# A change to a kernel

A Trainium2 kernel in raw Bass. Each change is traced through the code before it is run; then its result is given, and at the end why.

## The inputs

From the reference program:

~~~python
D_MODEL = 1024
BATCH = 1
SEQ = 512
DEPTH = 2
MEM_LEN = 256
N_EVEN = (DEPTH + 1) // 2
N_ODD = DEPTH // 2
NORM_EPS = 1e-6
RW_HEAD_DIM = 64
RW_DIM = D_MODEL // 2
RW_HEADS = RW_DIM // RW_HEAD_DIM
RW_DECAY_RANK = 64
RW_A_RANK = 64
RW_GATE_RANK = 128
RW_GN_EPS = 64e-5
RW_PROJ = 3 * RW_DIM + RW_DECAY_RANK + RW_A_RANK + RW_GATE_RANK
SSD_HEAD_DIM = 64
SSD_DIM = D_MODEL // 2
SSD_HEADS = SSD_DIM // SSD_HEAD_DIM
SSD_GROUPS = 2
SSD_STATE = 128
SSD_CONV = 3
SSD_CHUNK = 128
SSD_CONV_DIM = SSD_DIM + 2 * SSD_GROUPS * SSD_STATE
SSD_PROJ = SSD_DIM + SSD_CONV_DIM + SSD_HEADS
AB_PROJ = RW_PROJ + SSD_PROJ
AB_OUT = RW_DIM + SSD_DIM
HG_HEADS = 8
HG_KEY_DIM = 128
HG_VAL_DIM = D_MODEL // HG_HEADS
HG_KEY_WIDTH = HG_HEADS * HG_KEY_DIM
HG_VAL_WIDTH = HG_HEADS * HG_VAL_DIM
HG_CHUNK = 64
HG_PROJ = 3 * HG_KEY_WIDTH + 2 * HG_VAL_WIDTH
XA_HEADS = 4
XA_HEAD_DIM = D_MODEL // XA_HEADS
FFN_DIM = ((8 * D_MODEL + 3 * 256 - 1) // (3 * 256)) * 256
~~~

The reference program's inputs, by name, type and shape:

~~~text
x: float32 [1, 512, 1024]
mem: float32 [1, 256, 1024]
mix_norm: float32 [2, 1024]
ab_w_in: float32 [1, 1024, 3336]
ab_w_out: float32 [1, 1024, 1024]
rw_mu: float32 [1, 1792]
rw_w0: float32 [1, 2, 512]
rw_w2: float32 [1, 2, 64, 512]
rw_a0: float32 [1, 512]
rw_a2: float32 [1, 64, 512]
rw_g2: float32 [1, 128, 512]
rw_k_k: float32 [1, 512]
rw_k_a: float32 [1, 512]
rw_r_k: float32 [1, 8, 64]
rw_gn_w: float32 [1, 512]
rw_gn_b: float32 [1, 512]
ssd_conv_w: float32 [1, 3, 1024]
ssd_conv_b: float32 [1, 1024]
ssd_dt_bias: float32 [1, 2, 8]
ssd_a_log: float32 [1, 2, 8]
ssd_d: float32 [1, 8]
ssd_norm_w: float32 [1, 512]
hg_w_in: float32 [1, 1024, 5120]
hg_w_out: float32 [1, 1024, 1024]
hg_norm_w: float32 [1, 1024]
hg_lb: float32 [2, 1024]
xa_norm: float32 [2, 1024]
mem_norm: float32 [2, 1024]
xa_wq: float32 [2, 1024, 1024]
xa_wkv: float32 [2, 1024, 2048]
xa_wo: float32 [2, 1024, 1024]
ffn_norm: float32 [2, 1024]
ffn_w_in: float32 [2, 1024, 5632]
ffn_w_out: float32 [2, 2816, 1024]
final_norm: float32 [1024]
~~~

## The kernel

This version passes the check below. Parts that the changes do not touch are left out, as marked.

~~~python
from contextlib import ExitStack
import numpy as np
import concourse.bass as bass
from concourse import mybir
F32 = mybir.dt.float32
F32R = mybir.dt.float32r
U32 = mybir.dt.uint32
ALU = mybir.AluOpType
ACT = mybir.ActivationFunctionType
AXX = mybir.AxisListType.X
P = 128
D, T, MEM = 1024, 512, 256
KD = D // P
NC = T // P
HD = 64
# ... lines 16 to 18 left out
XS0, B0, C0, Z0, REV0 = 14, 18, 20, 22, 26
# ... lines 20 to 28 left out
    at, n = {}, 0
# ... lines 30 to 33 left out
        at[name] = n
# ... lines 35 to 39 left out
class Steps:
    def __init__(self, sem, names):
        self.opened = names[0] == "^"
        self.sem, self.names, self.next = sem, list(names[self.opened:]), 0
        self.value = {n: j + 1 for j, n in enumerate(self.names)}
        assert len(self.value) == len(self.names), "step names repeat"
    def one(self, name):
        assert self.names[self.next % len(self.names)] == name, (self.names[self.next % len(self.names)], name)
        self.next += 1
        return 1
    def at(self, name, i=0):
        return i * len(self.names) + (self.value[name] + self.opened)
    def passes(self, i):
        assert self.opened
        return i * len(self.names) + 1
class Ring:
    def __init__(self, slots, sems):
        self.slots, self.sems, self.base = slots, sems, [0, 0]
# ... lines 58 to 63 left out
    def at(self, u, n):
        return n * 16 + (self.base[u] + 16)
    def used(self, u, n):
# ... lines 67 to 71 left out
def fori(engine, n0, n1):
    return engine.Fori(n0, n1)
def build_program(nc, dram, out_d, scratch_d):
    ctx = ExitStack()
    with ctx:
        def sb(name, words):
            return ctx.enter_context(nc.sbuf_tensor(name, [P, words], F32))[:, :]
        banks = [ctx.enter_context(nc.psum_tensor(f"bank{i}", [P, 512], F32))[:, :] for i in range(8)]
# ... lines 80 to 93 left out
        def table(name, width=P, at=0):
            return tab[:, TAB[name] + at:TAB[name] + at + width]
        ident, ones, blk = table("ident"), table("ones"), table("blk")
        def col(name, j=0, n=1):
            return cols[:, COL[name] + j:COL[name] + j + n]
        def chunk(ap, c):
            return ap[:, c * P:(c + 1) * P]
# ... lines 101 to 106 left out
        def hold(engine, name):
            engine.sem_inc(held[name], 1)
# ... lines 109 to 112 left out
                def _(pool):
                    for s in taken:
                        pool.sem_clear(s)
# ... lines 116 to 118 left out
        def steps(**named):
            sems = {n: nc.alloc_semaphore(name=n) for n in named}
            taken.extend(sems.values())
            return [Steps(sems[n], v) for n, v in named.items()]
        def area(scope, name, words):
            return scope.enter_context(nc.sbuf_tensor(name, [P, words], F32))[:, :]
        def halves(scope, name, tiles, n=T):
# ... lines 126 to 219 left out
                def one(i, emptied):
                    for p in range(self.parts):
                        pe.wait_ge(self.lo_s.sem, self.lo_s.at(f"lo{p}", i))
                        if emptied and p % self.cuts == 0:
                            emptied(p // self.cuts, i - 1)
                        ready = self.ready if emptied is None and p == 0 else None
                        self.products(pe, p, p // self.cuts, ready).then_inc(self.pe_s.sem, self.pe_s.one(f"tile{p}"))
# ... lines 227 to 256 left out
        class NormSource:
            def __init__(self, scope, name, src, rhs, gain, width=T, room=None):
                self.src, self.rhs, self.gain, self.width = src, rhs, gain, width
                room = area(scope, name + "_norm", 5 * width) if room is None else room
# ... lines 261 to 295 left out
            def vector(self, dve):
                a_s, pe_s, v_s, g_s = self.a_s, self.pe_s, self.v_s, self.g_s
# ... lines 298 to 327 left out
                    def _(sp):
                        pr.sync(sp, following)
                    @block.tensor
                    def _(pe):
                        if source:
                            source.tensor(pe)
                        pr.tensor(pe, (pr.passes - 1, lambda u, i: pe.wait_ge(emptied_by.sem, emptied_by.at(f"{reader}{u}", i))))
                    @block.scalar
                    def _(act):
                        pr.first_hi(act)
                        if source:
                            source.scalar(act)
                        pr.scalar(act, (pr.passes, scalar and (
                            lambda i, u: scalar(act, i, u).then_inc(a_s.sem, a_s.one(f"a{u}")))))
                    @block.vector
                    def _(dve):
                        pr.first_lo(dve)
                        if source:
                            source.vector(dve)
                        pr.vector(dve, (pr.passes, vector and (
                            lambda i, u: vector(dve, i, u).then_inc(v_s.sem, v_s.one(f"v{u}")))))
                    @block.gpsimd
                    def _(pool):
                        if source:
                            source.gpsimd(pool)
                pr.end()
        def add_to_residual(scope, name, w, rhs, following, source=None, **shape):
            def add(dve, i, u):
# ... lines 356 to 359 left out
        proj = area(mixer0, "proj0", REV0 * T + 8 * T)
# ... lines 361 to 374 left out
        def rwkv_ssd_projection(outer):
            work = area(outer, "ab_work", 5160)
# ... lines 377 to 385 left out
            with ExitStack() as scope:
# ... lines 387 to 393 left out
                g_s, = steps(ab_reverse=["^", "fwd0", "rev0", "fwd1", "rev1"])
# ... lines 395 to 399 left out
                with nc.Block() as block:
                    @block.sync
                    def _(sp):
                        pr.sync(sp, None)
                        sp.wait_ge(dtv_s.sem, dtv_s.at("cum1"))
                        sp.dma_start(scratch_d.rearrange("(d h t) -> h d t", d=2, h=8),
                                     cum.rearrange("h (d t) -> h d t", d=2)).then_inc(stored_cum, 16)
                        sp.wait_ge(stored_cum, 16)
# ... lines 408 to 446 left out
                    def _(dve):
# ... lines 448 to 453 left out
                        for u in range(2):
                            dve.memset(raw[u][:, 0:1], 0.0).then_inc(set_s.sem, set_s.one(f"zero{2 * u}"))
                            dve.memset(raw[u][:, 513:514], 0.0).then_inc(set_s.sem, set_s.one(f"zero{2 * u + 1}"))
                        dve.tensor_scalar(mu_half, col("mu", 0, 14), 0.5, None, ALU.mult).then_inc(set_s.sem, set_s.one("half"))
                        dve.tensor_scalar(mu_rest, col("mu", 0, 14), -1.0, 1.0, ALU.mult, ALU.add).then_inc(set_s.sem, set_s.one("rest"))
                        dve.wait_ge(set_s.sem, set_s.at("rest"))
                        def rwkv_tile(i, u):
                            j = i * 2 + u
                            half = mu_half[:, bass.ds(j, 1)]
                            dve.wait_ge(act_s.sem, act_s.at(f"raw{u}", i))
                            dve.tensor_scalar(t1[u], raw[u][:, 1:513], mu_rest[:, bass.ds(j, 1)], None,
                                              ALU.mult).then_inc(v_s.sem, v_s.one(f"mid{u}"))
                            dve.wait_ge(v_s.sem, v_s.at(f"mid{u}", i))
                            dve.scalar_tensor_tensor(t2[u], raw[u][:, 0:512], half, t1[u],
                                                     ALU.mult, ALU.add).then_inc(v_s.sem, v_s.one(f"left{u}"))
                            dve.wait_ge(v_s.sem, v_s.at(f"left{u}", i))
                            dve.scalar_tensor_tensor(proj[:, bass.ds(i * (2 * T) + u * T, T)],
                                                     raw[u][:, 2:514], half, t2[u], ALU.mult, ALU.add).then_inc(v_s.sem, v_s.one(f"right{u}"))
                        def conv_tile(i, u):
                            def tap(n):
                                return cols[:, bass.ds(i * 8 + (COL["taps"] + 4 * u + n - 8 * nrw), 1)]
# ... lines 475 to 477 left out
                            dve.tensor_scalar(t1[u], raw[u][:, 1:513], tap(1), tap(3), ALU.mult, ALU.add).then_inc(vc_s.sem, vc_s.one(f"mid{u}"))
                            dve.wait_ge(vc_s.sem, vc_s.at(f"mid{u}", i0))
                            dve.scalar_tensor_tensor(t2[u], raw[u][:, 0:512], tap(0), t1[u],
                                                     ALU.mult, ALU.add).then_inc(vc_s.sem, vc_s.one(f"left{u}"))
                            dve.wait_ge(vc_s.sem, vc_s.at(f"left{u}", i0))
                            dve.scalar_tensor_tensor(conv[u], raw[u][:, 2:514], tap(2), t2[u],
                                                     ALU.mult, ALU.add).then_inc(vc_s.sem, vc_s.one(f"right{u}"))
                        pr.vector(dve, (nrw, rwkv_tile), (nx, conv_tile), (nz, None))
                        dve.wait_ge(dth_s.sem, dth_s.at("hi"))
                        dve.tensor_tensor(pr.wt[0].lo_flat, slots[0][:, 0:pr.words], as_f32(pr.wt[0].hi_flat),
                                          ALU.subtract).then_inc(dtl_s.sem, dtl_s.one("lo"))
                        dve.wait_ge(dtp_s.sem, dtp_s.at("dt"))
                        for d in range(2):
                            dve.tensor_scalar(dt_x[:, d * T:(d + 1) * T], banks[2][0:8, :],
                                                         cols[0:8, COL["dtb"] + d:COL["dtb"] + d + 1], None, ALU.add).then_inc(dtv_s.sem, dtv_s.one(f"x{d}"))
# ... lines 493 to 497 left out
                        for d in range(2):
                            dve.scalar_tensor_tensor(
                                dt[:, d * T:(d + 1) * T], dirs[d](dt_x[:, d * T:(d + 1) * T]), 0.0,
                                dirs[d](dt_m[:, d * T:(d + 1) * T]), ALU.max, ALU.add).then_inc(dtv_s.sem, dtv_s.one(f"dt{d}"))
                        dve.wait_ge(dtv_s.sem, dtv_s.at("dt1"))
                        for d in range(2):
                            dve.tensor_scalar(dt_x[:, d * T:(d + 1) * T], dt[:, d * T:(d + 1) * T],
                                                         decay_rate[:, d:d + 1], None, ALU.mult).then_inc(dtv_s.sem, dtv_s.one(f"la{d}"))
                        dve.wait_ge(dtv_s.sem, dtv_s.at("la1"))
                        for d in range(2):
                            dve.tensor_tensor_scan(cum[:, d * T:(d + 1) * T], tab[0:8, TAB["reset"]:TAB["reset"] + T],
                                                              dt_x[:, d * T:(d + 1) * T], 0.0, ALU.mult, ALU.add).then_inc(dtv_s.sem, dtv_s.one(f"cum{d}"))
                    @block.gpsimd
                    def _(pool):
                        pool.sem_inc(g_s.sem, 1)
                        source.gpsimd(pool)
                        with fori(pool, 0, nx) as i:
                            for u in range(2):
                                pool.wait_ge(ac_s.sem, ac_s.at(f"silu{u}", i))
                                for name, at, src in (("fwd", XS0, sil[u]), ("rev", REV0, sil[u][:, ::-1])):
                                    pool.tensor_copy(proj[:, bass.ds(i * (2 * T) + (at + u) * T, T)], src).then_inc(g_s.sem, g_s.one(f"{name}{u}"))
                pr.end()
            return dt, cum
        stored_cum = ctx.enter_context(nc.semaphore("cum_stored"))
        with ExitStack() as inner:
            dt_sb, cum_sb = rwkv_ssd_projection(inner)
# ... lines 524 to 702 stand in the diff
            with ExitStack() as scope:
                v_s, a_s, pe_s = steps(
                    gate_vec=["both"] + [f"skip{j}" for j in range(4)] + ["gated", "inverse"] + [f"out{j}" for j in range(4)],
                    gate_act=["square", "root0", "root1"], gate_pe=["sum0", "sum1"])
                with nc.Block() as block:
                    @block.vector
                    def _(dve):
                        dve.tensor_tensor(both.rearrange("p (j t) -> p j t", t=T), h3[:, 0:4, :], h3[:, 4:8, ::-1],
                                                   ALU.add).then_inc(v_s.sem, v_s.one("both"))
                        dve.wait_ge(v_s.sem, v_s.at("both"))
                        for j in range(4):
                            dve.scalar_tensor_tensor(skip[:, j * T:(j + 1) * T], p3[:, XS0 + j, :], col("ssd_d", j),
                                                              both[:, j * T:(j + 1) * T], ALU.mult, ALU.add).then_inc(v_s.sem, v_s.one(f"skip{j}"))
                        dve.wait_ge(v_s.sem, v_s.at("skip3"))
                        dve.tensor_tensor(hT[:, 4 * T:8 * T], skip, proj[:, Z0 * T:(Z0 + 4) * T], ALU.mult).then_inc(v_s.sem, v_s.one("gated"))
                        dve.wait_ge(a_s.sem, a_s.at("root1"))
                        dve.reciprocal(inv, root).then_inc(v_s.sem, v_s.one("inverse"))
                        dve.wait_ge(v_s.sem, v_s.at("inverse"))
                        for j in range(4):
                            dve.scalar_tensor_tensor(h3[:, 4 + j, :], h3[:, 4 + j, :], col("ssd_w", j),
                                                              inv[:, (j // 2) * T:(j // 2 + 1) * T], ALU.mult, ALU.mult).then_inc(v_s.sem, v_s.one(f"out{j}"))
                    @block.scalar
                    def _(act):
                        act.wait_ge(v_s.sem, v_s.at("gated"))
                        act.activation(sq, hT[:, 4 * T:8 * T], ACT.Square).then_inc(a_s.sem, a_s.one("square"))
                        for g in range(2):
                            act.wait_ge(pe_s.sem, pe_s.at(f"sum{g}"))
                            act.activation(root[:, g * T:(g + 1) * T], banks[g], ACT.Sqrt, bias=col("eps"),
                                                    scale=1.0 / 256).then_inc(a_s.sem, a_s.one(f"root{g}"))
                    @block.tensor
                    def _(pe):
                        pe.wait_ge(a_s.sem, a_s.at("square"))
                        for g in range(2):
                            for j in range(2):
                                ins = pe.matmul(banks[g], ones, sq[:, (2 * g + j) * T:(2 * g + j + 1) * T],
                                                start=j == 0, stop=j == 1)
                            ins.then_inc(pe_s.sem, pe_s.one(f"sum{g}"))
        with ExitStack() as inner:
            ssd(inner)
        with ExitStack() as inner:
            ssd_gate(inner)
        def rwkv(outer):
            spans = [[xT, 0, 8 * T], [proj, XS0 * T, REV0 * T + 8 * T], [dt_cum, 0, 4 * T],
                     [area(outer, "rw_work", RW_WORDS), 0, RW_WORDS]]
            def take(words):
                for s in spans:
                    if s[1] + words <= s[2]:
                        s[1] += words
                        return s[0][:, s[1] - words:s[1]]
                raise ValueError("no room")
            r_st, v_st, a_t, sg0, sg1, kk, km, b_t = (take(T) for _ in range(8))
            assert spans[0][1] == spans[0][2]
            sg, ka1 = [sg0, sg1], b_t
            low, sq, rk = take(T), take(T), take(T)
            cum, cen, cex, pos, neg, prv = (take(T) for _ in range(6))
            b_i, k_i, v_r = take(T), take(T), take(T)
            x_m = [take(T), take(T)]
            y_m = [take(T), take(T)]
            o_t, osq = take(T), take(T)
            def chunks_of_pairs():
                return take(2 * NC * P).rearrange("p (c w t) -> p c w t", c=NC, w=2)
# ... lines 764 to 766 left out
            x_t = [[take(T), take(T)] for d in range(2)]
            b_tok, k_tok, v_tok = ([take(T) for d in range(2)] for _ in range(3))
            state, added, rhs, sa = (take(P) for _ in range(4))
            vec, mid, carry = take(8), take(4), [take(4), take(4)]
            tanh_ad, gate_in = p3[:, 12, :], p3[:, 13, :]
            y_bank, z_bank, zt_bank = [4, 6], [3, 5], [7, 0]
            turn_bank = [3, 4, 5]
            score_bank = {("ac", 0, 0): 6, ("ac", 0, 1): 7, ("ac", 1, 0): 0, ("ac", 1, 1): 3,
# ... lines 775 to 795 left out
            scores = [f"{m}{h}{q}_%d" for m in ("ac", "be") for h in heads for q in range(2)]
            masked = scores[:3] + ["xa0_%d", "xt0_%d"] + scores[3:5] + ["xa1_%d", "xt1_%d"] + scores[5:]
            with ExitStack() as scope:
                zero_s, pre_a = steps(rw_zero=[f"{m}{d}{h}" for m in ("ac", "be") for d in range(2) for h in heads],
# ... lines 800 to 819 left out
                f_pe, f_act, f_vec = steps(
# ... lines 821 to 854 left out
                with nc.Block() as block:
                    @block.sync
                    def _(sp):
                        ring.prefetch(sp, dram["ab_out"])
                        sp.wait_ge(e_vec.sem, e_vec.at("carry_1", 3))
                        sp.wait_ge(e_pool.sem, e_pool.at("kI_1", 3))
                        sp.dma_start(xT, dram["xT"]).then_inc(loads, 16)
                        sp.wait_ge(loads, 32)
# ... lines 863 to 899 left out
                    def _(pe):
# ... lines 901 to 925 left out
                        def slot_I(t, ct, d, before):
                            kind, *which = slot_list[t]
                            prev = ("_0", ct) if d else ("_1", before)
                            if kind == "turn":
                                n, = which
                                src = (b_i, k_i, v_r)[n]
# ... lines 932 to 939 left out
                            if kind == "score":
# ... lines 941 to 955 left out
                                bank = banks[score_bank[m, h, q]].rearrange("p (c w) -> p c w", c=2)
# ... lines 957 to 1259 left out
        def cross_attention(n, outer):
# ... lines 1261 to 1301 left out
            def turned(h):
                return prob_t[h % 2].rearrange("p (b t) -> p b t", b=2)
            with nc.Block() as block:
                @block.sync
                def _(sp):
                    ring.prefetch(sp, dram[f"wo{n}"])
                @block.tensor
                def _(pe):
                    def scores(h):
# ... lines 1311 to 1338 left out
                def _(dve):
                    def scores(h):
# ... lines 1341 to 1362 left out
                def _(act):
                    def scores(h):
# ... lines 1365 to 1389 left out
                    def _(sp):
                        w_in.sync(sp, dram[f"f_out{n}"])
                    @block.tensor
                    def _(pe):
                        source.tensor(pe)
                        w_in.tensor(pe, (FT - 1, lambda u, i: pe.wait_ge(v_s.sem, v_s.at("gated", i)) if u
                                         else pe.wait_ge(a_s.sem, a_s.at("silu", i))))
# ... lines 1397 to 1424 left out
                    def _(pool):
                        source.gpsimd(pool)
# ... lines 1427 to 1430 left out
        def hgrn_projection(outer):
# ... lines 1432 to 1435 left out
            room = area(outer, "hg_gates", 2 * T + 24)
            sig = [room[:, u * T:(u + 1) * T] for u in range(2)]
            low, rest, top = (room[:, 2 * T + 8 * j:2 * T + 8 * j + 8] for j in range(3))
            a_s, f_s, pre_v, pre_a = steps(hg_emptied=["a0", "a1"], hg_gate=["^", "f0", "f1"],
# ... lines 1440 to 1442 left out
                def _(sp):
                    pr.sync(sp, None)
                @block.tensor
                def _(pe):
                    source.tensor(pe)
                    pr.tensor(pe, (pr.passes - 1, lambda u, i: pe.wait_ge(a_s.sem, a_s.at(f"a{u}", i))))
# ... lines 1449 to 1493 left out
                def _(pool):
                    source.gpsimd(pool)
            pr.end()
        def hgrn(outer):
            nl = len(LEVELS)
            words = 15400
            work = area(outer, "hg_work", words)
            used = [0]
            def take(n):
                used[0] += n
                assert used[0] <= words
                return work[:, used[0] - n:used[0]]
# ... lines 1506 to 1513 left out
            v_bank, k_bank, add_bank, o_bank, norm_bank = 4, 5, 6, [7, 4], [5, 6]
# ... lines 1515 to 1552 left out
            with nc.Block() as block:
                @block.sync
                def _(sp):
                    ring.prefetch(sp, dram["hg_out"])
# ... lines 1557 to 1628 left out
                                act.activation(ks[p][d], tot[p][d], ACT.Identity, scale=-1.0, bias=col("one")).then_inc(p_act.sem, p_act.one(f"ks_{d}"))
                    run(act, level, tail, prep)
                @block.tensor
                def _(pe):
# ... lines 1633 to 1657 left out
                    def tail(t, h, p):
                        turns = {1: ("v", 0), 2: ("k", 0), 3: ("v", 1), 4: ("k", 1)}
                        if t in turns:
                            m, d = turns[t]
                            src, bank = (i_d[d], v_bank) if m == "v" else (ks[p][d], k_bank)
# ... lines 1663 to 1768 left out
        def final_norm(outer):
            name, src, width, gain = "norm_final", x3, T, "final"
            dst = area(outer, "normed", KD * T).rearrange("p (n t) -> p n t", t=T)
# ... lines 1772 to 1778 left out
                    def _(sp):
                        for k in range(KD):
                            sp.wait_ge(v_s.sem, v_s.at(f"out{k}"))
                            sp.dma_start(out_d[:, k, :], dst[:, k, :]).then_inc(stored, 16)
                        sp.wait_ge(stored, 16 * KD)
                    @block.scalar
                    def _(act):
                        for k in range(KD):
                            act.activation(dst[:, k, :], src[:, k, :], ACT.Square).then_inc(act_s.sem, act_s.one(f"square{k}"))
                        act.wait_ge(pe_s.sem, pe_s.at("sum"))
                        act.activation(root, banks[0][:, 0:width], ACT.Sqrt, bias=col("eps"),
                                                  scale=1.0 / D).then_inc(act_s.sem, act_s.one("root"))
                    @block.tensor
                    def _(pe):
                        for k in range(KD):
                            pe.wait_ge(act_s.sem, act_s.at(f"square{k}"))
                            ins = pe.matmul(banks[0][:, 0:width], ones, dst[:, k, :], start=k == 0, stop=k == KD - 1)
                        ins.then_inc(pe_s.sem, pe_s.one("sum"))
# ... lines 1797 to 1833 left out
def kernel(**inputs):
# ... lines 1835 to 1842 left out
    zero = np.zeros((64, 512), f)
# ... lines 1844 to 1902 left out
~~~

## The check

Each version is built for the chip and then run in the instruction-level simulator with its race detector on. The run must end, and the outputs must be finite and agree with the reference within bounds. A version can fail by a data race, a semaphore race, a deadlock, NaN or inf, wrong values, a read of memory that it has not written, or a refusal by the build. The simulator fills memory that was never written with NaN and refuses most reads of bytes that still belong to an earlier tile. The race detector takes semaphore waits and drains, with what follows from them, as order. Queue order serves between TensorE's matmuls and transposes, except in the row-tile case below; on another engine it does not order a compute instruction's write after an earlier compute instruction's read, whatever the distance. It also counts as data races, when nothing orders them, two engines on one PSUM bank and 32-partition quadrant, reads included; two matmuls from different row tiles of one tiling mode into one bank and quadrant; and two Pool instructions in which different Q7 cores both read or both write the same 16 partitions, the cores being counted from each operand's start partition. A wait on an engine's compute instruction covers its earlier compute instructions. Most reads of SBUF or PSUM bytes last written under another tensor's name are refused, padding included.

## Change 1, to the kernel above

~~~diff
--- before.py
+++ after.py
@@ -524,179 +524,206 @@
         hT = area(mixer0, "hT0", KD * T)
         h3 = hT.rearrange("p (n t) -> p n t", t=T)
         def ssd(outer):
-            work, room = area(outer, "ssd_work", 4656), area(outer, "ssd_room", 5 * T)
+            work, room = area(outer, "ssd_work", 4656), area(outer, "ssd_room", 9 * T)
             cumb = work[:, 0:2048]
             xs_st, b_st, c_st = work[:, 2048:3072], work[:, 3072:3584], work[:, 3584:4096]
             state = work[:, 4112:4368]
             o = 4368
             dt_tok, cum_tok, ecum = work[:, o:o + 64], work[:, o + 64:o + 128], work[:, o + 128:o + 192]
             cum16, dt16, ecum16, eend, wdiff, wexp = (work[:, o + 192 + 16 * j:o + 208 + 16 * j] for j in range(6))
-            dec = room[:, 0:512]
-            mix = room[:, 512:1024]
-            sm, btok = room[:, 1024:1152], room[:, 1152:1280]
-            xdt, xdtw = room[:, 1280:1536], room[:, 1536:1792]
-            y1, y2 = room[:, 1792:2048], room[:, 2048:2304]
-            tmp = room[:, 2304:2560]
+            used = [0]
+            def take(n):
+                used[0] += n
+                return room[:, used[0] - n:used[0]]
+            dec, mix = [take(T), take(T)], [take(T), take(T)]
+            sm, btok = [take(P), take(P)], [take(P), take(P)]
+            xdt, xdtw, y2 = [take(256), take(256)], [take(256), take(256)], [take(256), take(256)]
+            y1, tmp = take(256), take(256)
+            score_bank, turn_bank, y_bank, off_bank, add_bank, back_bank = [0, 1], [2, 7], 3, 4, 5, 6
             def h4(ap):
                 return ap.rearrange("p (h w) -> p h w", h=4)
             def per_head(ap16, c, w):
                 return ap16[:, 4 * c:4 * c + 4].unsqueeze(2).broadcast_to([P, 4, w])
-            with ExitStack() as scope:
-                pre_pe, pre_v, pre_a = steps(ssd_pre_pe=["tok"], ssd_pre_vec=["dt_tok", "cum_tok", "mask"],
-                                             ssd_pre_act=["ecum"])
-                pe_s, a_s, v_s, g_s = steps(
-                    ssd_pe=["^"] + [f"{s}{c}" for c in range(NC) for s in ("scores", "turned", "off", "add", "y", "back")],
-                    ssd_act=["^", "xs", "b", "c", "eend", "wexp"] + [f"{s}{c}" for c in range(NC) for s in ("dec", "btok", "out")],
-                    ssd_vec=["^", "zero", "wdiff"] + [f"{s}{c}" for c in range(NC) for s in
-                                                 ("xdt", "xdtw", "sm", "cap", "mix", "y1", "hdecay", "hadd", "y2")],
-                    ssd_pool=["cum16", "dt16", "ecum16"] + [f"dec{c}" for c in range(NC)])
-                cumb_sem = ctx.enter_context(nc.semaphore("cumb_loaded"))
-                def each_pass(engine, body):
-                    with fori(engine, 0, 2) as d:
-                        with fori(engine, 0, 2) as g:
-                            body(d, g, d * 2 + g)
-                with nc.Block() as block:
-                    @block.sync
-                    def _(sp):
-                        def body(d, g, it):
-                            sp.wait_ge(v_s.sem, v_s.passes(it))
+            pre_pe, pre_v, pre_a = steps(ssd_pre_pe=["tok"], ssd_pre_vec=["dt_tok", "cum_tok"], ssd_pre_act=["ecum"])
+            def each_chunk(names):
+                return [f"{n}{c}" for c in range(NC) for n in names]
+            s_act, s_vec, s_pool = steps(ssd_S_act=["xs", "b", "c", "eend", "wexp"], ssd_S_vec=["zero", "wdiff"],
+                                         ssd_S_pool=["cum16", "dt16", "ecum16"])
+            f_pe, f_act, f_vec, f_pool = steps(
+                ssd_F_pe=each_chunk(["scores", "turned"]), ssd_F_act=each_chunk(["dec", "btok"]),
+                ssd_F_vec=each_chunk(["cap", "sm", "xdt", "xdtw", "mix"]), ssd_F_pool=each_chunk(["dec"]))
+            b_pe, b_act, b_vec = steps(
+                ssd_B_pe=["^"] + each_chunk(["off", "add", "y", "back"]), ssd_B_act=["^"] + each_chunk(["out"]),
+                ssd_B_vec=["^"] + each_chunk(["y1", "hdecay", "hadd", "y2"]))
+            cumb_sem = ctx.enter_context(nc.semaphore("cumb_loaded"))
+            def each_pass(engine, stage, front, back):
+                with fori(engine, 0, 2) as d:
+                    with fori(engine, 0, 2) as g:
+                        it = d * 2 + g
+                        stage(d, g, it)
+                        front(0, it)
+                        for c in range(NC):
+                            if c + 1 < NC:
+                                front(c + 1, it)
+                            back(c, d, g, it)
+            with nc.Block() as block:
+                @block.sync
+                def _(sp):
+                    with fori(sp, 0, 2) as d:
+                        with fori(sp, 0, 2) as g:
+                            sp.wait_ge(b_vec.sem, b_vec.passes(d * 2 + g))
                             sp.dma_start(cumb, scratch_d[bass.ds(d * (8 * T) + g * (4 * T), 4 * T)].partition_broadcast(P)
                                          ).then_inc(cumb_sem, 16)
-                        each_pass(sp, body)
-                    @block.tensor
-                    def _(pe):
-                        for d in range(2):
-                            for c in range(NC):
-                                w = d * T + c * P
-                                k = (d * NC + c) * 8
-                                pe.transpose(banks[0][:, k:k + 8], dt_sb[:, w:w + P], ident[0:8, 0:8])
-                                ins = pe.transpose(banks[1][:, k:k + 8], cum_sb[:, w:w + P], ident[0:8, 0:8])
-                        ins.then_inc(pre_pe.sem, pre_pe.one("tok"))
-                        pe.sem_inc(pe_s.sem, 1)
-                        def body(d, g, it):
-                            pe.wait_ge(v_s.sem, v_s.passes(it))
-                            pe.wait_ge(a_s.sem, a_s.at("c", it))
-                            for c in range(NC):
-                                if c:
-                                    pe.wait_ge(v_s.sem, v_s.at(f"sm{c - 1}", it))
-                                else:
-                                    pe.wait_ge(pre_v.sem, pre_v.at("cum_tok"))
-                                pe.matmul(banks[1][:, 0:P], chunk(b_st, c), chunk(c_st, c),
-                                                    start=True, stop=True).then_inc(pe_s.sem, pe_s.one(f"scores{c}"))
-                                if c:
-                                    pe.wait_ge(v_s.sem, v_s.at(f"xdt{c - 1}", it))
-                                    pe.wait_ge(a_s.sem, a_s.at(f"btok{c - 1}", it))
-                                for j in range(2):
-                                    pe.transpose(banks[2][:, j * P:(j + 1) * P], chunk(xs_st, NC * j + c), ident)
-                                pe.transpose(banks[2][:, 2 * P:3 * P], chunk(b_st, c), ident).then_inc(pe_s.sem, pe_s.one(f"turned{c}"))
-                                if c:
-                                    pe.wait_ge(v_s.sem, v_s.at(f"hadd{c - 1}", it))
-                                else:
-                                    pe.wait_ge(v_s.sem, v_s.at("zero", it))
-                                pe.matmul(banks[4][:, 0:256], chunk(c_st, c), state, start=True, stop=True).then_inc(pe_s.sem, pe_s.one(f"off{c}"))
-                                pe.wait_ge(v_s.sem, v_s.at(f"xdtw{c}", it))
-                                pe.wait_ge(a_s.sem, a_s.at(f"btok{c}", it))
-                                pe.matmul(banks[5][:, 0:256], btok, xdtw, start=True, stop=True).then_inc(pe_s.sem, pe_s.one(f"add{c}"))
-                                pe.wait_ge(v_s.sem, v_s.at(f"mix{c}", it))
-                                if c:
-                                    pe.wait_ge(v_s.sem, v_s.at(f"y2{c - 1}", it))
-                                for h in range(4):
-                                    ins = pe.matmul(banks[3][:, h * HD:(h + 1) * HD], chunk(mix, h),
-                                                    xdt[:, h * HD:(h + 1) * HD], start=True, stop=True)
-                                ins.then_inc(pe_s.sem, pe_s.one(f"y{c}"))
-                                pe.wait_ge(v_s.sem, v_s.at(f"y2{c}", it))
-                                if c:
-                                    pe.wait_ge(a_s.sem, a_s.at(f"out{c - 1}", it))
-                                for j in range(2):
-                                    ins = pe.transpose(banks[6][:, j * P:(j + 1) * P], y2[:, j * P:(j + 1) * P], ident)
-                                ins.then_inc(pe_s.sem, pe_s.one(f"back{c}"))
-                        each_pass(pe, body)
-                    @block.scalar
-                    def _(act):
-                        act.sem_inc(a_s.sem, 1)
-                        act.wait_ge(pre_v.sem, pre_v.at("cum_tok"))
-                        act.activation(ecum, cum_tok, ACT.Exp).then_inc(pre_a.sem, pre_a.one("ecum"))
-                        def body(d, g, it):
-                            act.wait_ge(pe_s.sem, pe_s.passes(it))
-                            act.wait_ge(v_s.sem, v_s.passes(it))
-                            base = d * (12 * T)
-                            act.activation(xs_st, proj[:, bass.ds(base + g * (2 * T) + XS0 * T, 2 * T)], ACT.Copy).then_inc(a_s.sem, a_s.one("xs"))
-                            act.activation(b_st, proj[:, bass.ds(base + g * T + B0 * T, T)], ACT.Copy).then_inc(a_s.sem, a_s.one("b"))
-                            act.activation(c_st, proj[:, bass.ds(base + g * T + C0 * T, T)], ACT.Copy).then_inc(a_s.sem, a_s.one("c"))
-                            act.wait_ge(cumb_sem, it * 16 + 16)
-                            ends = cumb.rearrange("p (h c t) -> p c h t", h=4, t=P)[:, :, :, P - 1]
-                            act.activation(eend.rearrange("p (c h) -> p c h", h=4), ends, ACT.Exp).then_inc(a_s.sem, a_s.one("eend"))
-                            act.wait_ge(v_s.sem, v_s.at("wdiff", it))
-                            act.activation(wexp, wdiff, ACT.Exp).then_inc(a_s.sem, a_s.one("wexp"))
-                            for c in range(NC):
-                                act.wait_ge(v_s.sem, v_s.at(f"cap{c}", it))
-                                act.activation(dec, dec, ACT.Exp).then_inc(a_s.sem, a_s.one(f"dec{c}"))
-                                act.wait_ge(pe_s.sem, pe_s.at(f"turned{c}", it))
-                                if c:
-                                    act.wait_ge(pe_s.sem, pe_s.at(f"add{c - 1}", it))
-                                act.activation(btok, banks[2][:, 2 * P:3 * P], ACT.Copy).then_inc(a_s.sem, a_s.one(f"btok{c}"))
-                                act.wait_ge(pe_s.sem, pe_s.at(f"back{c}", it))
-                                act.activation(h3[:, bass.ds(d * 4 + g * 2, 2), c * P:(c + 1) * P],
-                                                        banks[6][:, 0:256].rearrange("p (j t) -> p j t", t=P),
-                                                        ACT.Copy).then_inc(a_s.sem, a_s.one(f"out{c}"))
-                        each_pass(act, body)
-                    @block.gpsimd
-                    def _(pool):
-                        def body(d, g, it):
-                            pool.wait_ge(a_s.sem, a_s.passes(it))
-                            pool.wait_ge(v_s.sem, v_s.passes(it))
-                            pool.wait_ge(pre_a.sem, pre_a.at("ecum"))
-                            for name, dst, src in (("cum16", cum16, cum_tok), ("dt16", dt16, dt_tok), ("ecum16", ecum16, ecum)):
-                                pool.tensor_copy(dst.rearrange("p (c h) -> p c h", h=4),
-                                                          src.rearrange("p (n h) -> p n h", h=8)[:, bass.ds(d * 4, 4), bass.ds(g * 4, 4)]).then_inc(g_s.sem, g_s.one(name))
-                            pool.wait_ge(cumb_sem, it * 16 + 16)
-                            pool.wait_ge(g_s.sem, g_s.at("cum16", it))
-                            for c in range(NC):
-                                if c:
-                                    pool.wait_ge(v_s.sem, v_s.at(f"mix{c - 1}", it))
-                                pool.tensor_tensor(h4(dec), h4(cumb)[:, :, c * P:(c + 1) * P],
-                                                            per_head(cum16, c, P), ALU.subtract).then_inc(g_s.sem, g_s.one(f"dec{c}"))
-                        each_pass(pool, body)
-                    @block.vector
-                    def _(dve):
-                        dve.sem_inc(v_s.sem, 1)
-                        dve.wait_ge(pre_pe.sem, pre_pe.at("tok"))
-                        dve.tensor_copy(dt_tok, banks[0][:, 0:64]).then_inc(pre_v.sem, pre_v.one("dt_tok"))
-                        dve.tensor_copy(cum_tok, banks[1][:, 0:64]).then_inc(pre_v.sem, pre_v.one("cum_tok"))
-                        def body(d, g, it):
-                            dve.wait_ge(pe_s.sem, pe_s.passes(it))
-                            dve.memset(state, 0.0).then_inc(v_s.sem, v_s.one("zero"))
-                            dve.wait_ge(g_s.sem, g_s.at("ecum16", it))
-                            dve.wait_ge(cumb_sem, it * 16 + 16)
-                            ends = cumb.rearrange("p (h c t) -> p c h t", h=4, t=P)[:, :, :, P - 1]
-                            dve.tensor_tensor(wdiff.rearrange("p (c h) -> p c h", h=4), ends,
-                                                       cum16.rearrange("p (c h) -> p c h", h=4), ALU.subtract).then_inc(v_s.sem, v_s.one("wdiff"))
-                            for c in range(NC):
-                                dve.wait_ge(pe_s.sem, pe_s.at(f"turned{c}", it))
-                                if c:
-                                    dve.wait_ge(pe_s.sem, pe_s.at(f"y{c - 1}", it))
-                                dve.tensor_tensor(h4(xdt), h4(banks[2][:, 0:256]), per_head(dt16, c, HD), ALU.mult).then_inc(v_s.sem, v_s.one(f"xdt{c}"))
-                                dve.wait_ge(a_s.sem, a_s.at("wexp", it))
-                                dve.wait_ge(v_s.sem, v_s.at(f"xdt{c}", it))
-                                dve.tensor_tensor(h4(xdtw), h4(xdt), per_head(wexp, c, HD), ALU.mult).then_inc(v_s.sem, v_s.one(f"xdtw{c}"))
-                                dve.wait_ge(pe_s.sem, pe_s.at(f"scores{c}", it))
-                                dve.tensor_tensor(sm, banks[1][:, 0:P], table("incl"), ALU.mult).then_inc(v_s.sem, v_s.one(f"sm{c}"))
-                                dve.wait_ge(g_s.sem, g_s.at(f"dec{c}", it))
-                                dve.tensor_scalar(dec, dec, 0.0, None, ALU.min).then_inc(v_s.sem, v_s.one(f"cap{c}"))
-                                dve.wait_ge(a_s.sem, a_s.at(f"dec{c}", it))
-                                dve.wait_ge(v_s.sem, v_s.at(f"sm{c}", it))
-                                dve.tensor_tensor(h4(mix), h4(dec), sm.unsqueeze(1).broadcast_to([P, 4, P]), ALU.mult).then_inc(v_s.sem, v_s.one(f"mix{c}"))
-                                dve.wait_ge(pe_s.sem, pe_s.at(f"off{c}", it))
-                                dve.tensor_tensor(h4(y1), h4(banks[4][:, 0:256]), per_head(ecum16, c, HD), ALU.mult).then_inc(v_s.sem, v_s.one(f"y1{c}"))
-                                dve.tensor_tensor(h4(tmp), h4(state), per_head(eend, c, HD), ALU.mult).then_inc(v_s.sem, v_s.one(f"hdecay{c}"))
-                                dve.wait_ge(pe_s.sem, pe_s.at(f"add{c}", it))
-                                dve.wait_ge(v_s.sem, v_s.at(f"hdecay{c}", it))
-                                dve.tensor_tensor(state, banks[5][:, 0:256], tmp, ALU.add).then_inc(v_s.sem, v_s.one(f"hadd{c}"))
-                                dve.wait_ge(pe_s.sem, pe_s.at(f"y{c}", it))
-                                if c:
-                                    dve.wait_ge(pe_s.sem, pe_s.at(f"back{c - 1}", it))
-                                dve.tensor_tensor(y2, banks[3][:, 0:256], y1, ALU.add).then_inc(v_s.sem, v_s.one(f"y2{c}"))
-                        each_pass(dve, body)
+                @block.tensor
+                def _(pe):
+                    for d in range(2):
+                        for c in range(NC):
+                            w = d * T + c * P
+                            k = (d * NC + c) * 8
+                            pe.transpose(banks[0][:, k:k + 8], dt_sb[:, w:w + P], ident[0:8, 0:8])
+                            ins = pe.transpose(banks[1][:, k:k + 8], cum_sb[:, w:w + P], ident[0:8, 0:8])
+                    ins.then_inc(pre_pe.sem, pre_pe.one("tok"))
+                    pe.wait_ge(pre_v.sem, pre_v.at("cum_tok"))
+                    pe.sem_inc(b_pe.sem, 1)
+                    def stage(d, g, it):
+                        pe.wait_ge(b_vec.sem, b_vec.passes(it))
+                        pe.wait_ge(s_act.sem, s_act.at("c", it))
+                    def front(c, it):
+                        u = c % 2
+                        if c >= 2:
+                            pe.wait_ge(f_vec.sem, f_vec.at(f"sm{c - 2}", it))
+                        pe.matmul(banks[score_bank[u]][:, 0:P], chunk(b_st, c), chunk(c_st, c), start=True, stop=True
+                                  ).then_inc(f_pe.sem, f_pe.one(f"scores{c}"))
+                        if c >= 2:
+                            pe.wait_ge(f_vec.sem, f_vec.at(f"xdt{c - 2}", it))
+                            pe.wait_ge(f_act.sem, f_act.at(f"btok{c - 2}", it))
+                        bank = banks[turn_bank[u]]
+                        for j in range(2):
+                            pe.transpose(chunk(bank, j), chunk(xs_st, NC * j + c), ident)
+                        pe.transpose(chunk(bank, 2), chunk(b_st, c), ident).then_inc(f_pe.sem, f_pe.one(f"turned{c}"))
+                    def back(c, d, g, it):
+                        u = c % 2
+                        if c:
+                            pe.wait_ge(b_vec.sem, b_vec.at(f"hadd{c - 1}", it))
+                        else:
+                            pe.wait_ge(s_vec.sem, s_vec.at("zero", it))
+                        pe.matmul(banks[off_bank][:, 0:256], chunk(c_st, c), state, start=True, stop=True).then_inc(b_pe.sem, b_pe.one(f"off{c}"))
+                        pe.wait_ge(f_vec.sem, f_vec.at(f"xdtw{c}", it))
+                        pe.wait_ge(f_act.sem, f_act.at(f"btok{c}", it))
+                        pe.matmul(banks[add_bank][:, 0:256], btok[u], xdtw[u], start=True, stop=True).then_inc(b_pe.sem, b_pe.one(f"add{c}"))
+                        pe.wait_ge(f_vec.sem, f_vec.at(f"mix{c}", it))
+                        if c:
+                            pe.wait_ge(b_vec.sem, b_vec.at(f"y2{c - 1}", it))
+                        for h in range(4):
+                            ins = pe.matmul(banks[y_bank][:, h * HD:(h + 1) * HD], chunk(mix[u], h),
+                                            xdt[u][:, h * HD:(h + 1) * HD], start=True, stop=True)
+                        ins.then_inc(b_pe.sem, b_pe.one(f"y{c}"))
+                        pe.wait_ge(b_vec.sem, b_vec.at(f"y2{c}", it))
+                        if c:
+                            pe.wait_ge(b_act.sem, b_act.at(f"out{c - 1}", it))
+                        else:
+                            pe.wait_ge(b_act.sem, b_act.passes(it))
+                        for j in range(2):
+                            ins = pe.transpose(chunk(banks[back_bank], j), chunk(y2[u], j), ident)
+                        ins.then_inc(b_pe.sem, b_pe.one(f"back{c}"))
+                    each_pass(pe, stage, front, back)
+                @block.scalar
+                def _(act):
+                    act.sem_inc(b_act.sem, 1)
+                    act.wait_ge(pre_v.sem, pre_v.at("cum_tok"))
+                    act.activation(ecum, cum_tok, ACT.Exp).then_inc(pre_a.sem, pre_a.one("ecum"))
+                    def stage(d, g, it):
+                        act.wait_ge(b_pe.sem, b_pe.passes(it))
+                        act.wait_ge(b_vec.sem, b_vec.passes(it))
+                        base = d * (12 * T)
+                        act.activation(xs_st, proj[:, bass.ds(base + g * (2 * T) + XS0 * T, 2 * T)], ACT.Copy).then_inc(s_act.sem, s_act.one("xs"))
+                        act.activation(b_st, proj[:, bass.ds(base + g * T + B0 * T, T)], ACT.Copy).then_inc(s_act.sem, s_act.one("b"))
+                        act.activation(c_st, proj[:, bass.ds(base + g * T + C0 * T, T)], ACT.Copy).then_inc(s_act.sem, s_act.one("c"))
+                        act.wait_ge(cumb_sem, it * 16 + 16)
+                        ends = cumb.rearrange("p (h c t) -> p c h t", h=4, t=P)[:, :, :, P - 1]
+                        act.activation(eend.rearrange("p (c h) -> p c h", h=4), ends, ACT.Exp).then_inc(s_act.sem, s_act.one("eend"))
+                        act.wait_ge(s_vec.sem, s_vec.at("wdiff", it))
+                        act.activation(wexp, wdiff, ACT.Exp).then_inc(s_act.sem, s_act.one("wexp"))
+                    def front(c, it):
+                        u = c % 2
+                        act.wait_ge(f_vec.sem, f_vec.at(f"cap{c}", it))
+                        act.activation(dec[u], dec[u], ACT.Exp).then_inc(f_act.sem, f_act.one(f"dec{c}"))
+                        act.wait_ge(f_pe.sem, f_pe.at(f"turned{c}", it))
+                        if c >= 2:
+                            act.wait_ge(b_pe.sem, b_pe.at(f"add{c - 2}", it))
+                        act.activation(btok[u], chunk(banks[turn_bank[u]], 2), ACT.Copy).then_inc(f_act.sem, f_act.one(f"btok{c}"))
+                    def back(c, d, g, it):
+                        act.wait_ge(b_pe.sem, b_pe.at(f"back{c}", it))
+                        act.activation(h3[:, bass.ds(d * 4 + g * 2, 2), c * P:(c + 1) * P],
+                                       banks[back_bank][:, 0:256].rearrange("p (j t) -> p j t", t=P),
+                                       ACT.Copy).then_inc(b_act.sem, b_act.one(f"out{c}"))
+                    each_pass(act, stage, front, back)
+                @block.gpsimd
+                def _(pool):
+                    def stage(d, g, it):
+                        pool.wait_ge(b_vec.sem, b_vec.passes(it))
+                        pool.wait_ge(pre_a.sem, pre_a.at("ecum"))
+                        hold(pool, "pool")
+                        for name, dst, src in (("cum16", cum16, cum_tok), ("dt16", dt16, dt_tok), ("ecum16", ecum16, ecum)):
+                            pool.tensor_copy(dst.rearrange("p (c h) -> p c h", h=4),
+                                             src.rearrange("p (n h) -> p n h", h=8)[:, bass.ds(d * 4, 4), bass.ds(g * 4, 4)]
+                                             ).then_inc(s_pool.sem, s_pool.one(name))
+                        pool.wait_ge(cumb_sem, it * 16 + 16)
+                        pool.wait_ge(s_pool.sem, s_pool.at("cum16", it))
+                    def front(c, it):
+                        if c >= 2:
+                            pool.wait_ge(f_vec.sem, f_vec.at(f"mix{c - 2}", it))
+                        pool.tensor_tensor(h4(dec[c % 2]), h4(cumb)[:, :, c * P:(c + 1) * P], per_head(cum16, c, P),
+                                           ALU.subtract).then_inc(f_pool.sem, f_pool.one(f"dec{c}"))
+                    def back(c, d, g, it):
+                        pass
+                    each_pass(pool, stage, front, back)
+                @block.vector
+                def _(dve):
+                    dve.sem_inc(b_vec.sem, 1)
+                    dve.wait_ge(pre_pe.sem, pre_pe.at("tok"))
+                    dve.tensor_copy(dt_tok, banks[0][:, 0:64]).then_inc(pre_v.sem, pre_v.one("dt_tok"))
+                    dve.tensor_copy(cum_tok, banks[1][:, 0:64]).then_inc(pre_v.sem, pre_v.one("cum_tok"))
+                    def stage(d, g, it):
+                        dve.wait_ge(b_pe.sem, b_pe.passes(it))
+                        dve.memset(state, 0.0).then_inc(s_vec.sem, s_vec.one("zero"))
+                        dve.wait_ge(s_pool.sem, s_pool.at("ecum16", it))
+                        dve.wait_ge(cumb_sem, it * 16 + 16)
+                        ends = cumb.rearrange("p (h c t) -> p c h t", h=4, t=P)[:, :, :, P - 1]
+                        dve.tensor_tensor(wdiff.rearrange("p (c h) -> p c h", h=4), ends,
+                                          cum16.rearrange("p (c h) -> p c h", h=4), ALU.subtract).then_inc(s_vec.sem, s_vec.one("wdiff"))
+                    def front(c, it):
+                        u = c % 2
+                        dve.wait_ge(f_pool.sem, f_pool.at(f"dec{c}", it))
+                        dve.tensor_scalar(dec[u], dec[u], 0.0, None, ALU.min).then_inc(f_vec.sem, f_vec.one(f"cap{c}"))
+                        dve.wait_ge(f_pe.sem, f_pe.at(f"scores{c}", it))
+                        if c >= 2:
+                            dve.wait_ge(f_vec.sem, f_vec.at(f"mix{c - 2}", it))
+                        dve.tensor_tensor(sm[u], banks[score_bank[u]][:, 0:P], table("incl"), ALU.mult).then_inc(f_vec.sem, f_vec.one(f"sm{c}"))
+                        dve.wait_ge(f_pe.sem, f_pe.at(f"turned{c}", it))
+                        if c >= 2:
+                            dve.wait_ge(b_pe.sem, b_pe.at(f"y{c - 2}", it))
+                        dve.tensor_tensor(h4(xdt[u]), h4(banks[turn_bank[u]][:, 0:256]), per_head(dt16, c, HD), ALU.mult).then_inc(f_vec.sem, f_vec.one(f"xdt{c}"))
+                        dve.wait_ge(s_act.sem, s_act.at("wexp", it))
+                        dve.wait_ge(f_vec.sem, f_vec.at(f"xdt{c}", it))
+                        dve.tensor_tensor(h4(xdtw[u]), h4(xdt[u]), per_head(wexp, c, HD), ALU.mult).then_inc(f_vec.sem, f_vec.one(f"xdtw{c}"))
+                        dve.wait_ge(f_act.sem, f_act.at(f"dec{c}", it))
+                        dve.tensor_tensor(h4(mix[u]), h4(dec[u]), sm[u].unsqueeze(1).broadcast_to([P, 4, P]), ALU.mult).then_inc(f_vec.sem, f_vec.one(f"mix{c}"))
+                    def back(c, d, g, it):
+                        u = c % 2
+                        dve.wait_ge(b_pe.sem, b_pe.at(f"off{c}", it))
+                        if c:
+                            dve.wait_ge(b_vec.sem, b_vec.at(f"y2{c - 1}", it))
+                        dve.tensor_tensor(h4(y1), h4(banks[off_bank][:, 0:256]), per_head(ecum16, c, HD), ALU.mult).then_inc(b_vec.sem, b_vec.one(f"y1{c}"))
+                        dve.tensor_tensor(h4(tmp), h4(state), per_head(eend, c, HD), ALU.mult).then_inc(b_vec.sem, b_vec.one(f"hdecay{c}"))
+                        dve.wait_ge(b_pe.sem, b_pe.at(f"add{c}", it))
+                        dve.wait_ge(b_vec.sem, b_vec.at(f"hdecay{c}", it))
+                        dve.tensor_tensor(state, banks[add_bank][:, 0:256], tmp, ALU.add).then_inc(b_vec.sem, b_vec.one(f"hadd{c}"))
+                        dve.wait_ge(b_pe.sem, b_pe.at(f"y{c}", it))
+                        if c >= 2:
+                            dve.wait_ge(b_pe.sem, b_pe.at(f"back{c - 2}", it))
+                        dve.tensor_tensor(y2[u], banks[y_bank][:, 0:256], y1, ALU.add).then_inc(b_vec.sem, b_vec.one(f"y2{c}"))
+                    each_pass(dve, stage, front, back)
         def ssd_gate(outer):
             both, skip, sq = (area(outer, "gate_" + n, 4 * T) for n in ("both", "skip", "square"))
             root, inv = (area(outer, "gate_" + n, 2 * T) for n in ("root", "inverse"))
~~~

### Trace

1. Hunks, in order.
   - `room` grows from 5*T to 9*T; `take` cuts it. `dec`, `mix`, `sm`, `btok`, `xdt`, `xdtw`, `y2` become pairs; `y1`, `tmp` stay single.
   - Banks: scores 0/1, turned 2/7, y 3, off 4, add 5, back 6.
   - Semaphores split into S (stage), F (front), B (back) groups; only B groups are opened with "^".
   - `each_pass` emits front0, front1, back0, front2, back1, front3, back2, back3.
   - SP: the cumb load waits on `b_vec.passes`.
   - PE: front (scores, turned) and back (off, add, y, back).
   - ACT: front (dec exp, btok) and back (out).
   - Pool: adds `hold(pool, "pool")`; the wait on ACT's pass count goes.
   - DVE: front order becomes cap, sm, xdt, xdtw, mix; it was xdt, xdtw, sm, cap, mix.

2. Does `take` stay in `room`? dec 1024 + mix 1024 + sm 256 + btok 256 + xdt 512 + xdtw 512 + y2 512 + y1 256 + tmp 256 = 4608 = 9*512. Exact fit. The growth is 2048 words, 8 KiB a partition; the total allocation is not printed.

3. Do the step names match the order of `one`? F_vec per chunk is cap, sm, xdt, xdtw, mix, and front emits that. B_vec y1, hdecay, hadd, y2 matches. F_pe scores, turned; B_pe off, add, y, back; F_act dec, btok: all match, for c=0..3. PE, ACT and DVE each do one `sem_inc` of 1 for their opened group, so `passes(0)` = 1 is met, and `passes(1)` is 17 for b_pe (4*4+1), 17 for b_vec, 5 for b_act. The assertions hold.

4. Can the new order deadlock? Pass 0: PE issues scores0, turned0, scores1, turned1 with no c>=2 waits, then off0 (zero), add0 (xdtw0, btok0), y0 (mix0), then waits for y2_0. DVE runs front0 and front1, which need only those PE steps, Pool dec0/dec1 and ACT dec0/dec1; then back0 gives y2_0. ACT has finished front1 and waits for back0. PE front2 waits sm0, xdt0, btok0, all past. Pool dec2 waits mix0, past. Middle trip c=2 on DVE: y0 and mix0 are past. Last trip: back3 waits hadd2, y2_2, out2, all earlier in their queues. No cycle.

5. SBUF reuse in a pass. `dec[0]` at c=2: Pool waits mix0, the last reader. `sm[0]` at c=2: DVE waits mix0. `xdt[0]`, `xdtw[0]`, `mix[0]` at c=2: DVE waits y0, and PE's y0 follows add0, so all three readers are done. `btok[0]` at c=2: ACT waits add0. `y2[0]` at c=2: DVE waits back0. `y1` and `tmp` at c=1: y1 waits `y2{c - 1}`, which covers hadd0's read of tmp. `state`: hadd waits add (past off) and hdecay. Closed.

6. Does mix read a finished sm? There is no wait on sm itself, but the wait on `f_vec.at("xdt{c}")` is the third step of the chunk and sm is the second, so it covers sm. `dt16` comes before ecum16, for which stage waited; `eend` comes before wexp.

7. Pass boundary. DVE waits `b_pe.passes(it)`; back3 follows y2_3, so earlier DVE work is covered as well. Pool waits `b_vec.passes`; its own dec3 read of cum16 was passed on through cap3 to y2_3. ACT waits both. SP's write of cumb comes after y2_3, which follows Pool's dec3, DVE's wdiff and, by wexp, ACT's eend. The dropped ACT pass wait guarded nothing that Pool writes.

8. `hold` increments `held["pool"]`, whose setup is in left-out lines; nothing printed turns on it.

9. PSUM, bank by bank.
   - Banks 0/1: the preliminary transposes are read by DVE, and PE waits `cum_tok` before the passes. Later, scores at c>=2 waits `sm{c - 2}`.
   - Bank 4: off(c+1) waits hadd(c), which follows y1(c).
   - Bank 5: the same hadd wait stands before add(c+1).
   - Bank 3: y(c+1) waits y2(c).
   - Bank 6: PE waits `out{c - 1}`, or `b_act.passes(it)` for c=0. The last out3 is covered by value 5 at it=1.
   - Banks 2/7, PE side: turned at c>=2 waits `xdt{c - 2}` and `btok{c - 2}`.

10. Banks 2/7 have two readers. DVE: `h4(banks[turn_bank[u]][:, 0:256])` in xdt. ACT: `chunk(banks[turn_bank[u]], 2)` in btok, words 256..383 of the same bank, all 128 partitions. What orders xdt{c} against btok{c}?
   - Old code: DVE issued xdt, xdtw, sm, cap. ACT waited `cap{c}` before btok, so xdt had completed. That was the only order between them.
   - New code, c=0, it=0: cap0 brings f_vec to 1, sm0 to 2, xdt0 to 3. ACT waits f_vec >= 1, runs dec0, waits f_pe >= 2 (turned0), and reads bank 2. It never waits for 3.
   - DVE after sm0 waits f_pe >= 2 and reads bank 2. Its first wait on ACT's front is `f_act.at("dec0")`, placed before mix0 and after xdt0; no DVE wait names btok0.

11. Could a transitive wait close it? ACT's front at c=2 adds `add{c - 2}`, that is add0, which follows xdtw0 and says nothing of xdt2. DVE's front at c=2 adds y0 and mix0, saying nothing of btok2. In front3, add1 and y1 (PE) are older likewise. The pair is open for all four chunks in bank 2 (c=0, 2) and bank 7 (c=1, 3), in every pass. The Trainium skill's page "PSUM — Partial Sum Buffer" states that ScalarE reading and VectorE reading one bank × 32-partition quadrant raises the collision error, disjoint columns included. The check counts unordered reads on one bank as a data race.

12. Does bank 2 against 7 across chunks add more? btok0 against xdt1 touch different banks. btok0 against xdt2: PE's turned2 waits btok0 and xdt2 waits turned2, so ordered. Only the same-chunk pair is open.

13. Weighing: names, space inside `room`, deadlock, SBUF reuse and pass boundaries close. Moving cap ahead of xdt took away the only order between DVE's and ACT's reads of the turned bank. The missing order is present from chunk 0 of the first pass and depends on no timing. A data race by PSUM bank conflict is the expected first failure.

Verdict before the run: it fails with a data race (chance of passing: 4 in 100).

### Result

The version failed with a data race.

~~~text
PsumBankConflict: PSUM bank conflict (core 0): Activation READ(bank2) and the earlier DVE READ(bank2) both use PSUM bank 2, partitions 0-31, and nothing orders them: the earlier instruction is DVE instruction #133 and engine Activation is only synchronized with DVE instructions through #131.
Prior Instruction I-1432 : DVE TensorTensor wait:S[ssd_F_pe]>=R[DVE_tmp_1429] out=[dt.float32@ssd_room_set+2560:[[4608, 128], [1, 256]]] in=[dt.float32@bank2_set:[[512, 128], [1, 256]], dt.float32@ssd_work_set+4576:[[4656, 128], [1, 4], [0, 64]]] op=AluOpType.mult  update:S[ssd_F_vec]++1
Current Instruction I-1221 : ACT Activation wait:S[ssd_F_pe]>=R[Activation_tmp_1218] out=[dt.float32@ssd_room_set+2304:[[4608, 128], [1, 128]]] in=[dt.float32@bank2_set+256:[[512, 128], [1, 128]], 0, 1, 0] func=ActivationFunctionType.Copy  update:S[ssd_F_act]++1
~~~

## Trying a fix

Step 10 found this: DVE #133 is xdt0 writing room word 2560, the Activation is btok0 writing word 2304, and #131 is cap0, its only wait. btok needs a wait on `xdt{c}`; placed there, the new DVE order and dec's early Exp stay.

~~~diff
--- before.py
+++ after.py
@@ -650,4 +650,5 @@
                         act.activation(dec[u], dec[u], ACT.Exp).then_inc(f_act.sem, f_act.one(f"dec{c}"))
                         act.wait_ge(f_pe.sem, f_pe.at(f"turned{c}", it))
+                        act.wait_ge(f_vec.sem, f_vec.at(f"xdt{c}", it))
                         if c >= 2:
                             act.wait_ge(b_pe.sem, b_pe.at(f"add{c - 2}", it))
~~~

The wait puts every btok read after the same chunk's xdt read, in banks 2 and 7 and in all passes. It cannot close a cycle: xdt{c} needs turned{c}, earlier DVE work and, from chunk 2, y{c-2}, none of which needs btok{c}. No step count or space changes. The other banks and the pass boundaries close on paper. What remains is a second fault hidden by the first, perhaps around `hold`, whose setup is left out. Chance of passing: 90 in 100.

The patched version passed the check.

The pass confirms that the added wait orders the two readers; the patched version was not run on a chip. It cures the fault in every chunk. It gives up letting `btok` run ahead of `sm` and `xdt`, and keeps the reordered front. The try calls `cap0` "its only wait": it is ACT's only wait on `f_vec` there, as ACT also waits for `turned0`. A wait on `btok{c}` before `xdt{c}` is another place to mend.

## Why change 1 failed

The deciding rule stands in the message and in the Trainium skill's "PSUM — Partial Sum Buffer": ScalarE and VectorE must not use one bank and quadrant at once, reads at disjoint columns included. That page measured a collision error and wrong read data, so a chip is harmed when the reads overlap in time. Before the change, ACT's wait for `cap{c}` protected the read, because the DVE issued `cap{c}` after `xdt{c}`.

The trace in hindsight. Step 10 decided it by finding that ACT's wait stops short of `xdt0` and that no DVE wait names `btok0`. Step 11 holds too: `add{c - 2}` and `y{c - 2}` concern older chunks. Recounted, the `room` slices sum to 4608 words and the pass values are 17, 17 and 5, as steps 2 and 3 have them. Step 4's "need only" is too narrow: the DVE's `front` also waits for ACT's `wexp`. ACT issues that in its stage after `wdiff`, which the DVE issues before its own `front`, so the finding of no cycle stands. Step 7's "guarded nothing that Pool writes" is too wide: Pool rewrites `dec`, which ACT's Exp also reads and writes. The wait was redundant there, because `b_vec.passes` counts `y2_3`, which follows `mix3`, and `mix3` waits for ACT's `dec3`. Step 2's allocation total and step 8's `hold` rest on left-out lines; the patched version keeps both, so neither breaks the check. Its pass also supports steps 4 to 7, 9 and 12 under the simulator. The trace named no second fault, and none showed.

To carry over. When a change reorders one engine's steps, check every other engine's wait on those steps for what it used to cover. Where ScalarE and VectorE read the same quadrant of one PSUM bank, confirm that a wait or a drain, or a chain of them, still orders the two reads, even at disjoint columns.
